# A change to a kernel

A Trainium2 kernel in raw Bass for eight cores. Each change is traced through the code before it is run; then its result is given, and at the end why.

## The inputs

From the reference program:

~~~python
D_MODEL = 1024
BATCH = 2
SEQ = 8192
DEPTH = 1
D_MIX = D_MODEL
CONF_WIDTH = D_MIX // 2
SCONV_WIDTH = D_MIX - CONF_WIDTH
CONF_KERNEL = 31
SCONV_KERNEL = 3
D_IN = 2 * CONF_WIDTH + 3 * SCONV_WIDTH
N_GROUPS = 4
EXPERTS_PER_GROUP = 4
N_EXPERTS = N_GROUPS * EXPERTS_PER_GROUP
TOP_K_IN_GROUP = 2
D_EXPERT = 256
D_PLE = 256
LN_EPS = 1e-5
ALPHA = (2.0 * DEPTH) ** 0.25
BETA = (8.0 * DEPTH) ** -0.25
def setup_inputs(seed: int = 0) -> dict:
    key = jax.random.key(seed)
    ks = jax.random.split(key, 32)
    f32 = jnp.float32
    nrm = lambda k, shape, s: jax.random.normal(k, shape, f32) * s
    L = DEPTH
    return {
        "x": nrm(ks[0], (BATCH, SEQ, D_MODEL), 1.0),
        "p": nrm(ks[1], (DEPTH, BATCH, SEQ, D_PLE), 1.0),
        "ln_in_g": 1.0 + nrm(ks[2], (D_MODEL,), 0.02),
        "ln_in_b": nrm(ks[3], (D_MODEL,), 0.02),
        "w_in": nrm(ks[4], (L, D_MODEL, D_IN), D_MODEL ** -0.5),
        "b_in": nrm(ks[5], (L, D_IN), 0.02),
        "conf_dw_w": nrm(ks[6], (L, CONF_KERNEL, CONF_WIDTH), CONF_KERNEL ** -0.5),
        "conf_dw_b": nrm(ks[7], (L, CONF_WIDTH), 0.02),
        "conf_ln_g": 1.0 + nrm(ks[8], (L, CONF_WIDTH), 0.02),
        "conf_ln_b": nrm(ks[9], (L, CONF_WIDTH), 0.02),
        "sc_w": nrm(ks[10], (L, SCONV_KERNEL, SCONV_WIDTH), SCONV_KERNEL ** -0.5),
        "sc_b": nrm(ks[11], (L, SCONV_WIDTH), 0.02),
        "w_out": nrm(ks[12], (L, D_MIX, D_MODEL), BETA * D_MIX ** -0.5),
        "b_out": nrm(ks[13], (L, D_MODEL), 0.02),
        "ln1_g": 1.0 + nrm(ks[14], (L, D_MODEL), 0.02),
        "ln1_b": nrm(ks[15], (L, D_MODEL), 0.02),
        "w_rg": nrm(ks[16], (L, D_MODEL, N_GROUPS), D_MODEL ** -0.5),
        "b_rg": nrm(ks[17], (L, N_GROUPS), 0.01),
        "w_re": nrm(ks[18], (L, D_MODEL, N_EXPERTS), D_MODEL ** -0.5),
        "b_re": nrm(ks[19], (L, N_EXPERTS), 0.01),
        "w_gate": nrm(ks[20], (L, N_EXPERTS, D_MODEL, D_EXPERT), D_MODEL ** -0.5),
        "w_up": nrm(ks[21], (L, N_EXPERTS, D_MODEL, D_EXPERT), D_MODEL ** -0.5),
        "w_down": nrm(ks[22], (L, N_EXPERTS, D_EXPERT, D_MODEL), BETA * D_EXPERT ** -0.5),
        "w_pg": nrm(ks[23], (L, D_MODEL, D_MODEL), D_MODEL ** -0.5),
        "b_pg": nrm(ks[24], (L, D_MODEL), 0.02),
        "w_pp": nrm(ks[25], (L, D_PLE, D_MODEL), BETA * D_PLE ** -0.5),
        "ln2_g": 1.0 + nrm(ks[26], (L, D_MODEL), 0.02),
        "ln2_b": nrm(ks[27], (L, D_MODEL), 0.02),
    }
~~~

## The kernel

This version passes the check below. Parts that the changes do not touch are left out, as marked.

~~~python
import contextlib
import numpy as np
import concourse.bass as bass
import concourse.mybir as mybir
from concourse.bass_utils import run_bass_kernel_spmd
F32 = mybir.dt.float32
I32 = mybir.dt.int32
BF16 = mybir.dt.bfloat16
AF = mybir.ActivationFunctionType
ALU = mybir.AluOpType
AX = mybir.AxisListType
NCORES = 8
SBUF0 = 16512
SBUF_SIZE = 212800
NT = 2048
HALO = 32
D = 1024
DIN = 2560
NE = 16
DE = 256
DPLE = 256
NSLOT = 128
NCLASS = 24
EPS = 1e-5
ALPHA = 2.0 ** 0.25
BIG = 1.0e30
PP_BIN = 0
PP_LNG = 20
PP_LNB = 28
PP_DWW = 36
PP_DWB = 160
PP_CLG = 164
PP_CLB = 168
PP_SCW = 172
PP_SCB = 184
PP_MASK = 188
PP_N = 189
R_LNIG, R_LNIB, R_L1G, R_L1B, R_L2G, R_L2B, R_BOUT, R_BPG, R_CDB = [i * 1024 for i in range(9)]
class SemBook:
    def __init__(self, nc, stack):
        self.nc = nc
        self.stack = stack
        self.by_name = {}
    def __call__(self, name):
        if name not in self.by_name:
            self.by_name[name] = self.nc.alloc_semaphore(name="s_" + name)
        return self.by_name[name]
class Turn:
    def __init__(self, sem):
        self.eng = None
        self.sem = sem
        self.n = 0
    def on(self, eng):
        self.eng = eng
        return self
    def step(self, ins):
        ins.then_inc(self.sem, 1)
        self.n += 1
    def sync(self):
        if self.n:
            self.eng.wait_ge(self.sem, self.n)
class Area:
    def __init__(self, nc, start, end):
        self.nc = nc
        self.at = SBUF0 + start
        self.end = SBUF0 + end
    def __call__(self, name, shape, dtype):
        size = 2 if dtype == BF16 else 4
        for n in shape[1:]:
            size *= n
        t = self.nc.alloc_sbuf_tensor_at(name, shape, dtype, offset=self.at)
        self.at += (size + 31) // 32 * 32
        assert self.at <= self.end, (name, self.at - SBUF0)
        return t
def build_nc():
    nc = bass.Bass("TRN2", target_bir_lowering=False)
    dt_in = lambda n, s: nc.dram_tensor(n, s, F32, kind="ExternalInput").ap()
# ... lines 78 to 95 left out
    out = nc.dram_tensor("out", [NT, D], F32, kind="ExternalOutput").ap()
    x1_dram = nc.dram_tensor("x1_spill", [NT, D], F32).ap()
    xh_dram = nc.dram_tensor("xh_spill", [NT + NSLOT, D], BF16).ap()
    y_dram = nc.dram_tensor("y_spill", [NT, D], F32).ap()
    g_dram = nc.dram_tensor("g_spill", [512, 4, 520], BF16).ap()
    flags_dram = nc.dram_tensor("flags_spill", [1, 16], I32).ap()
# ... lines 102 to 106 left out
    with contextlib.ExitStack() as st:
        sm = SemBook(nc, st)
        dve_in_order = Turn(sm("dve_in_order"))
        banks = [st.enter_context(nc.psum_tensor("pb%d" % i, [128, 512], F32)) for i in range(8)]
        def bkb(i):
            return banks[i][:].bitcast(BF16)
# ... lines 113 to 131 left out
        def ppc(c, n=1):
            return pps[:, c:c + n]
# ... lines 134 to 140 left out
        NRES = 5
# ... lines 142 to 156 left out
        G = one("G", [128, 16, 136], BF16)
# ... lines 158 to 198 left out
        JA = 20
# ... lines 200 to 203 left out
        hs = [slice(0, 512), slice(512, 1024)]
# ... lines 205 to 207 left out
        NSLOTS = 45
        def at_ct(p):
            return 8 * p + 8
        def at_out(g):
            return 8 * (g // 4) + 9 + g % 4
        def at_ln1(g):
            return 8 * (g // 4) + 13 + g % 4 if g < 12 else at_out(g) + 1
        def at_xt(g):
            return at_ln1(g) + 1
        def at_logit(g):
            return at_ln1(g) + 2
        def at_top(p):
            return (20, 28, 37, 40)[p]
        def tiles_at(k, slot_of, n=16):
            return [g for g in range(n) if slot_of(g) == k]
        def nproj(sl):
            return 2 if sl < 4 else 3
# ... lines 225 to 242 left out
        USE = {key: n for n, key in enumerate(use_order)}
        def bank_of(*key):
            return banks[USE[key] % 7]
        def free_sem(*key):
            return sm("bank_free%d" % (USE[key] % 7))
        def slab_cols(sl):
            return (sl * 256, 256) if sl < 4 else (1024 + (sl - 4) * 384, 384)
        def rows_of(dram, g, first=0):
            r0 = first + 512 * (g // 4)
            return dram[r0:r0 + 512, :].rearrange("(u q) d -> q u d", q=4)[g % 4]
# ... lines 253 to 256 left out
        def load_expert(eng, e_, part):
            wgu, wd = wslot[e_ % 12]
            if part == 0:
                eng.dma_start(out=wgu[:, :, 0:256], in_=w_gate[e_].rearrange("(dc p) f -> p dc f", p=128)).then_inc(
                    sm("w_exp%d" % (e_ % 12)), 16)
            elif part == 1:
                eng.dma_start(out=wgu[:, :, 256:512], in_=w_up[e_].rearrange("(dc p) f -> p dc f", p=128)).then_inc(
                    sm("w_exp%d" % (e_ % 12)), 16)
            else:
                eng.dma_start(out=wd[:], in_=w_down[e_].rearrange("(fc p) d -> p fc d", p=128)).then_inc(
                    sm("w_exp%d" % (e_ % 12)), 16)
        def mixer_sync(eng):
            def full(*key):
                eng.wait_ge(sm("bank_full"), USE[key] + 1)
# ... lines 271 to 335 left out
        def mixer_tensor(eng):
            def bank(*key):
                n = USE[key]
                if n >= 7:
                    eng.wait_ge(sm("bank_free%d" % (n % 7)), n // 7)
                return banks[n % 7]
            def transposes(tt):
                for j in range(4):
                    eng.wait_ge(sm("xcb_done"), 4 * tt + j + 1)
                for dc in range(8):
                    b = bank("x", tt, dc)[:].bitcast(BF16)
                    for j in range(4):
                        i_ = eng.transpose(b[:, j * 128:(j + 1) * 128], chunk(xcb[j], dc), idb[:])
                    i_.then_inc(sm("bank_full"), 1)
# ... lines 350 to 356 left out
            for k in range(NSLOTS):
# ... lines 358 to 388 left out
                for g in tiles_at(k, at_out):
# ... lines 390 to 399 left out
                    for h in range(2):
# ... lines 401 to 403 left out
                        for c in range(4):
                            eng.matmul(b[:, :], catA[:, c, qc], wob[:, c, hs[h]], start=False, stop=False)
                        eng.matmul(b[:, :], ones_b[0:33, :], brow_hl[:, hs[h]], start=False, stop=True).then_inc(
                            sm("bank_full"), 1)
                if tt < 4 and sl in (5, 6):
# ... lines 409 to 470 left out
        def mixer_scalar(eng):
            def full(*key):
                eng.wait_ge(sm("bank_full"), USE[key] + 1)
            def taps_of(j0, j1):
                for j in range(j0, j1):
                    i_ = eng.activation(wt_taps[:, :, j], wk[:], AF.Copy, bias=0.0, scale=mask32[:, j:j + 1])
                return i_
            def evacuate(tt):
                if tt >= 2:
                    full("pj", tt - 2, 7, 2)
                for dc in range(0, 8, 2 if tt == 0 else 1):
                    full("x", tt, dc)
                    i_ = eng.activation(xnT[tt % 2][:, dc, :], bank_of("x", tt, dc)[:].bitcast(BF16)[:, 0:512], AF.Identity,
                                        bias=ppc(PP_LNB + dc), scale=ppc(PP_LNG + dc))
                    i_.then_inc(free_sem("x", tt, dc), 1)
                    n = USE["x", tt, dc]
                    eng.wait_ge(sm("bank_free%d" % (n % 7)), n // 7 + 1)
                    eng.sem_inc(sm("xnT_done"), 1)
            eng.wait_ge(sm("xh_stats"), 1)
            eng.activation(rs_in[0:32, 16:17], mv_in[0:32, 16, 1:2], AF.Sqrt, bias=EPS, scale=1.0).then_inc(sm("xh_std"), 1)
            eng.wait_ge(sm("wk_in"), 32)
            taps_of(0, 4)
            eng.wait_ge(sm("x_stats"), 4)
            eng.activation(rs_in[:, 0:4], mv_in[:, 0:4, 1], AF.Sqrt, bias=EPS, scale=1.0).then_inc(sm("x_std"), 1)
            eng.wait_ge(sm("pps_in"), 16)
            full("xh")
# ... lines 497 to 503 left out
            for k in range(NSLOTS):
# ... lines 505 to 509 left out
                if tt < 4:
# ... lines 511 to 515 left out
                    if sl < 4:
                        eng.activation(sv[n % 3][:], bank_of("pj", tt, sl, 1)[:], AF.Sigmoid, bias=ppc(PP_BIN + 2 * i + 1),
                                       scale=1.0).then_inc(free_sem("pj", tt, sl, 1), 1)
                    else:
                        eng.activation(sv[n % 3][:], bank_of("pj", tt, sl, 1)[:], AF.Identity,
                                       bias=ppc(PP_BIN + 8 + 3 * i + 1), scale=1.0).then_inc(free_sem("pj", tt, sl, 1), 1)
                if tt == 0:
                    full("halo", sl)
                    if sl < 4:
                        if i >= 1:
                            eng.wait_ge(sm("glu_h1"), i)
                        eng.activation(htmp[0][:], bank_of("halo", sl)[:, 32:64], AF.Sigmoid, bias=ppc(PP_BIN + 2 * i + 1),
                                       scale=1.0).then_inc(sm("halo_sig"), 1)
                    else:
                        if i >= 1:
                            eng.wait_ge(sm("cv_h1"), i)
                        eng.activation(htmp[2][:], bank_of("halo", sl)[:, 32:64], AF.Identity, bias=ppc(PP_BIN + 8 + 3 * i + 1),
                                       scale=1.0).then_inc(sm("halo_v"), 1)
                for p in tiles_at(k, at_ct, 4):
                    if p >= 1:
                        full("o", 4 * p - 1, 1)
                    for i in range(4):
                        full("ct", p, i)
                        eng.activation(catA[:, i, :], bank_of("ct", p, i)[:], AF.Silu, bias=ppc(PP_CLB + i),
                                       scale=ppc(PP_CLG + i)).then_inc(free_sem("ct", p, i), 1)
                for p in tiles_at(k, at_top, 4):
                    eng.wait_ge(sm("dg_done"), p + 1)
                    eng.activation(exg[:], dg[:], AF.Exp, bias=0.0, scale=1.0).then_inc(sm("exg_done"), 1)
                    eng.wait_ge(sm("e21_in"), p + 1)
                    eng.activation(e21[:], e21[:], AF.Exp, bias=0.0, scale=1.0).then_inc(sm("e21_done"), 1)
                if sl == 5 and 1 <= tt <= 3:
                    g0 = 4 * (tt - 1)
                    eng.wait_ge(sm("mv1_done"), g0 + 4)
                    eng.activation(rs1[:, g0:g0 + 4], mv1[:, g0:g0 + 4, 1], AF.Sqrt, bias=EPS, scale=1.0).then_inc(sm("std1_done"), 4)
                for g in tiles_at(k, at_out):
                    if g >= 12:
                        eng.wait_ge(sm("mv1_done"), g + 1)
                        eng.activation(rs1[:, g:g + 1], mv1[:, g, 1:2], AF.Sqrt, bias=EPS, scale=1.0).then_inc(sm("std1_done"), 1)
                if sl == 5 and tt < 3:
                    g0 = 4 * (tt + 1)
                    eng.wait_ge(sm("x_stats"), g0 + 4)
                    eng.activation(rs_in[:, g0:g0 + 4], mv_in[:, g0:g0 + 4, 1], AF.Sqrt, bias=EPS, scale=1.0).then_inc(sm("x_std"), 1)
                if sl == 7 and tt < 4:
                    eng.wait_ge(sm("c_mv"), 4 * (tt + 1))
                    if tt >= 1:
                        eng.wait_ge(sm("c_norm"), 4 * tt)
                    eng.activation(crs[:], cmv[:, :, 1], AF.Sqrt, bias=EPS, scale=1.0).then_inc(sm("c_std"), 1)
                if sl == 7 and tt < 3:
                    evacuate(tt + 1)
# ... lines 565 to 575 left out
        def mixer_vector(eng):
            own = dve_in_order.on(eng)
            def seq(ins):
                own.step(ins)
                own.sync()
            def full(*key):
                eng.wait_ge(sm("bank_full"), USE[key] + 1)
            def freed(*key):
                n = USE[key]
                eng.wait_ge(sm("bank_free%d" % (n % 7)), n // 7 + 1)
            def x_stats(tt, j):
                g = tt * 4 + j
                eng.wait_ge(sm("rows_in%d" % j), 16 * (tt + 1))
                eng.bn_stats(sth[:, j, 0, :], xt4[:, j, 0:512])
                seq(eng.bn_stats(sth[:, j, 1, :], xt4[:, j, 512:1024]))
                eng.bn_aggr(mv_in[:, g, :], sth[:, j, :, :]).then_inc(sm("x_stats"), 1)
            def x_norm(tt):
                g0 = tt * 4
                eng.wait_ge(sm("x_std"), tt + 1)
                seq(eng.reciprocal(rs_in[:, g0:g0 + 4], rs_in[:, g0:g0 + 4]))
                for j in range(4):
                    g = g0 + j
                    eng.tensor_scalar(xcb[j], two(xt4[:, j, :]), mv_in[:, g, 0:1], rs_in[:, g:g + 1],
                                      ALU.subtract, ALU.mult).then_inc(sm("xcb_done"), 1)
            def taps(o, cv_, w, t_):
                return eng.scalar_tensor_tensor(o, cv_, ppc(w), t_, ALU.mult, ALU.add)
# ... lines 602 to 604 left out
            seq(eng.bn_stats(sth[0:32, 4, 1, :], xth[:, 512:1024]))
            eng.bn_aggr(mv_in[0:32, 16, :], sth[0:32, 4, :, :]).then_inc(sm("xh_stats"), 1)
            for j in range(4):
                x_stats(0, j)
# ... lines 609 to 615 left out
            for dc in range(1, 8, 2):
# ... lines 617 to 619 left out
                eng.tensor_scalar(xnT[0][:, dc, :], bank_of("x", 0, dc)[:].bitcast(BF16)[:, 0:512], ppc(PP_LNG + dc),
                                  ppc(PP_LNB + dc), ALU.mult, ALU.add).then_inc(free_sem("x", 0, dc), 1)
                freed("x", 0, dc)
                eng.sem_inc(sm("xnT_odd"), 1)
# ... lines 624 to 628 left out
            for k in range(NSLOTS):
# ... lines 630 to 641 left out
                if tt < 4 and sl < 4:
# ... lines 643 to 648 left out
                    eng.scalar_tensor_tensor(gl[n % 2][:, :, 8:136], quad(bank_of("pj", tt, sl, 0)[:]), ppc(PP_BIN + 2 * i),
                                             quad(sv[k % 3][:]), ALU.add, ALU.mult).then_inc(free_sem("pj", tt, sl, 0), 1)
                    freed("pj", tt, sl, 0)
                    eng.sem_inc(sm("sv_done"), 1)
                    if tt > 0:
                        eng.sem_inc(sm("glu_done"), 1)
                    else:
                        eng.wait_ge(sm("halo_sig"), i + 1)
                        eng.scalar_tensor_tensor(htmp[1][:], bank_of("halo", sl)[:, 0:32], ppc(PP_BIN + 2 * i), htmp[0][:],
                                                 ALU.add, ALU.mult).then_inc(free_sem("halo", sl), 1)
                        freed("halo", sl)
                        eng.sem_inc(sm("glu_h1"), 1)
# ... lines 661 to 663 left out
                if tt < 4 and sl >= 4:
# ... lines 665 to 670 left out
                    eng.scalar_tensor_tensor(cv[:, i % 2, :, 1:129], quad(bank_of("pj", tt, sl, 0)[:]), ppc(cb_),
                                             quad(sv[k % 3][:]), ALU.add, ALU.mult).then_inc(free_sem("pj", tt, sl, 0), 1)
                    freed("pj", tt, sl, 0)
                    eng.sem_inc(sm("sv_done"), 1)
# ... lines 675 to 698 left out
                if tt < 4 and sl in (5, 6):
                    for i in (2 * (sl - 5), 2 * (sl - 5) + 1):
# ... lines 701 to 705 left out
                        eng.tensor_tensor(cvo[:, :, 128 * i:128 * i + 128].rearrange("p s (r j) -> p r s j", r=4),
                                          bank_of("cv", tt, i)[:].rearrange("p (r s j) -> p r s j", r=4, s=4),
                                          bc_cb[:, 128 * i:128 * i + 128].rearrange("p (r j) -> p r j", r=4).unsqueeze(2).to_broadcast(
                                              [128, 4, 4, 32]), ALU.add).then_inc(free_sem("cv", tt, i), 1)
                    if sl == 6:
                        for i in range(4):
# ... lines 712 to 720 left out
                if k == 7:
                    eng.wait_ge(sm("b_const_in"), 176)
                    for part in (0, 32):
                        seq(eng.scalar_tensor_tensor(brow_f[part:part + 1, :], brow_f2[part:part + 1, :], ALPHA,
                                                     brow_f[part:part + 1, :], ALU.mult, ALU.add))
                        seq(eng.tensor_copy(brow_hl[part:part + 1, :], brow_f[part:part + 1, :]))
                    eng.tensor_tensor(brow_hl[32:33, :], brow_f[32:33, :], brow_hl[32:33, :], ALU.subtract).then_inc(
                        sm("brow_done"), 1)
                    eng.tensor_copy(tri_b[:], tri_f[:]).then_inc(sm("tri_done"), 1)
# ... lines 730 to 734 left out
                for g in tiles_at(k, at_out):
                    own.sync()
                    for h in range(2):
                        full("o", g, h)
                        eng.scalar_tensor_tensor(res[g % NRES][:, hs[h]], res[g % NRES][:, hs[h]], rs_in[:, g:g + 1],
                                                 bank_of("o", g, h)[:], ALU.mult, ALU.add).then_inc(free_sem("o", g, h), 1)
                    freed("o", g, 0)
                    eng.bn_stats(st1[:, g % 4, 0, :], res[g % NRES][:, 0:512])
                    freed("o", g, 1)
                    seq(eng.bn_stats(st1[:, g % 4, 1, :], res[g % NRES][:, 512:1024]))
                    eng.bn_aggr(mv1[:, g, :], st1[:, g % 4, :, :]).then_inc(sm("mv1_done"), 1)
                for g in tiles_at(k, at_ln1):
                    r_ = res[g % NRES]
# ... lines 748 to 754 left out
                    seq(eng.scalar_tensor_tensor(r_[:], r_[:], mv1[:, g, 0:1], bc_g1[:], ALU.subtract, ALU.mult))
                    eng.scalar_tensor_tensor(r_[:], r_[:], rs1[:, g:g + 1], bc_b1[:], ALU.mult, ALU.add).then_inc(
                        sm("x1_done"), 1)
                if tt < 3 and sl < 4:
# ... lines 759 to 761 left out
                for p in tiles_at(k, at_top, 4):
                    lgG = lg[p % 2][:, :, 0:4]
                    lgE4 = lg[p % 2][:, :, 4:20].rearrange("p a (g e) -> p a g e", g=4)
                    seq(eng.tensor_reduce(gmax[:], lgG, AX.X, ALU.max))
                    eng.tensor_tensor(dg[:], lgG, bc4(gmax), ALU.subtract).then_inc(sm("dg_done"), 1)
                    seq(eng.tensor_tensor(eq[:], lgG, bc4(gmax), ALU.is_equal))
                    seq(eng.tensor_tensor(eq[:], eq[:], prio, ALU.mult))
# ... lines 769 to 778 left out
                    seq(eng.tensor_reduce(m2_[:], le[:], AX.X, ALU.max))
                    eng.tensor_tensor(e21[:], m2_[:], m1[:], ALU.subtract).then_inc(sm("e21_in"), 1)
                    seq(eng.tensor_tensor(eq[:], le[:], bc4(m2_), ALU.is_equal))
                    seq(eng.tensor_tensor(eq[:], eq[:], prio, ALU.mult))
# ... lines 783 to 860 left out
            def full(*key):
                eng.wait_ge(sm("bank_full"), USE[key] + 1)
            def load_slab(s):
                c0, ncol = slab_cols(s % 8)
                if s >= 3:
                    b_ = s - 3
                    full("pj", b_ // 8, b_ % 8, nproj(b_ % 8) - 1)
                    if b_ < 8:
                        full("halo", b_)
                eng.dma_start(out=wslab[s % 3][:, :, 0:ncol], in_=w_in_v[:, :, c0:c0 + ncol]).then_inc(
                    sm("w_in%d" % (s % 3)), 16)
# ... lines 872 to 908 left out
        NYB = 3
# ... lines 910 to 912 left out
        PAIRS = [(a, b) for a in range(4) for b in range(a + 1, 4)]
        def expert_of(u):
            return 4 * (u // 12) + PAIRS[(u // 2) % 6][u % 2]
        def y_banks(i):
            return banks[4 + 2 * (i % 2)], banks[5 + 2 * (i % 2)]
        OV_PE, OV_ACT, OV_DVE = 13, 6, 9
        FB_PE, FB_ACT, FB_DVE = 49, 18, 33
        def load_flags(eng, name):
            eng.wait_ge(sm("flags_out"), 16)
            r = eng.alloc_register("fl_" + name)
            eng.reg_load(r, flags_dram[0:1, 0:1])
            return eng.snap(r)
        def experts_tensor(eng):
            def x_tr(i):
                eng.wait_ge(sm("xg_in%d" % (i % 4)), 16 * (i // 4 + 1))
                if i >= 1:
                    eng.wait_ge(sm("xT_done"), i)
                for dc in range(8):
                    i_ = eng.transpose(bkb(0)[:, dc * 128:(dc + 1) * 128], xg[i % 4][:, dc * 128:(dc + 1) * 128], idb[:])
                i_.then_inc(sm("xg_tr"), 1)
            def gate_up(u):
                e_ = expert_of(u)
                eng.wait_ge(sm("w_exp%d" % (e_ % 12)), 48 * (e_ // 12 + 1))
                eng.wait_ge(sm("xT_done"), u // 2 + 1)
                if u >= 2:
                    eng.wait_ge(sm("hid_done"), u - 1)
                if u >= 12 and u % 12 < 2:
                    eng.wait_ge(sm("ov_dve"), OV_DVE * (u // 12))
                for dc in range(8):
                    i_ = eng.matmul(banks[1 + u % 2][:, :], xT[(u // 2) % 2][:, dc, :], wslot[e_ % 12][0][:, dc, :],
                                    start=dc == 0, stop=dc == 7)
                i_.then_inc(sm("gu_done"), 1)
            def h_tr(u):
                eng.wait_ge(sm("hid_done"), u + 1)
                if u >= 1:
                    eng.wait_ge(sm("hT_done"), u)
                for fc in range(2):
                    i_ = eng.transpose(bkb(3)[:, fc * 128:(fc + 1) * 128], hid[u % 2][:, fc * 128:(fc + 1) * 128], idb[:])
                i_.then_inc(sm("h_tr"), 1)
# ... lines 952 to 968 left out
                def ov_gate_up(k):
                    e_ = 4 * g + k
                    if k >= 2:
                        eng.wait_ge(sm("ov_dve"), OV_DVE * g + 2 * (k - 2) + 1)
                    for dc in range(8):
                        i_ = eng.matmul(banks[1 + k % 2][:, :], xTo[:, dc, :], wslot[e_ % 12][0][:, dc, :], start=dc == 0, stop=dc == 7)
                    i_.then_inc(sm("ov_pe"), 1)
# ... lines 976 to 1063 left out
        def experts_scalar(eng):
            def x_copy(i):
                eng.wait_ge(sm("xg_tr"), i + 1)
                if i >= 2:
                    eng.wait_ge(sm("gu_done"), 2 * i - 2)
                eng.copy(xT[i % 2][:], bkb(0).rearrange("p (c t) -> p c t", c=8)).then_inc(sm("xT_done"), 1)
            def y_copy(i):
                eng.wait_ge(sm("down_done"), 2 * i + 2)
                if i >= NYB:
                    eng.wait_ge(sm("y_out%d" % (i % NYB)), 16 * (i // NYB))
                eng.copy(yb[i % NYB][:, 0:512], y_banks(i)[0][:]).then_inc(sm("y0_done"), 1)
# ... lines 1075 to 1077 left out
            for g in range(4):
                for i in range(6 * g, 6 * g + 6):
                    for u in (2 * i, 2 * i + 1):
                        eng.wait_ge(sm("gu_done"), u + 1)
                        if u >= 2:
                            eng.wait_ge(sm("hid_done"), u - 1)
                        eng.activation(sg[u % 2][:], banks[1 + u % 2][:, 0:256], AF.Silu, bias=0.0, scale=1.0).then_inc(
                            sm("silu_done"), 1)
                        if u % 2 == 0 and i + 1 < 6 * g + 6:
# ... lines 1087 to 1094 left out
                with eng.If(((flags >> g) & 1) != 0):
# ... lines 1096 to 1098 left out
                    for k in range(4):
# ... lines 1100 to 1102 left out
                        else:
                            eng.wait_ge(sm("ov_dve"), OV_DVE * g + 2 * (k - 2) + 1)
                        eng.activation(sg[k % 2][:], banks[1 + k % 2][:, 0:256], AF.Silu, bias=0.0, scale=1.0).then_inc(sm("ov_act"), 1)
                    eng.wait_ge(sm("ov_pe"), n + 13)
                    if g >= 1:
# ... lines 1108 to 1112 left out
            with eng.If(((flags >> 4) & 1) != 0):
                eng.wait_ge(sm("yo_out"), 64)
                for s in range(16):
# ... lines 1116 to 1118 left out
                    for e_ in range(NE):
                        eng.wait_ge(sm("fb_pe"), n + 3 * e_ + 2)
                        if e_ >= 1 or s >= 1:
                            eng.wait_ge(sm("fb_dve"), FB_DVE * s + 2 * e_ - 1)
                        eng.activation(sg[0][:], banks[1][:, 0:256], AF.Silu, bias=0.0, scale=1.0).then_inc(sm("fb_act"), 1)
                    eng.wait_ge(sm("fb_pe"), n + FB_PE)
                    eng.wait_ge(sm("fb_dve"), FB_DVE * (s + 1))
# ... lines 1126 to 1129 left out
            def h_copy(u):
                eng.wait_ge(sm("h_tr"), u + 1)
                if u >= 2:
                    eng.wait_ge(sm("down_done"), u - 1)
                eng.tensor_copy(hT[u % 2][:], bkb(3)[:, 0:256].rearrange("p (c t) -> p c t", c=2)).then_inc(sm("hT_done"), 1)
            def y_copy(i):
                eng.wait_ge(sm("down_done"), 2 * i + 2)
                if i >= NYB:
                    eng.wait_ge(sm("y_out%d" % (i % NYB)), 16 * (i // NYB))
                eng.tensor_copy(yb[i % NYB][:, 512:1024], y_banks(i)[1][:]).then_inc(sm("y1_done"), 1)
# ... lines 1140 to 1196 left out
        def experts_gpsimd(eng):
            def gather(i):
                if i >= 4:
                    eng.wait_ge(sm("xg_tr"), i - 3)
                eng.indirect_dma_start(out=xg[i % 4][:, :], out_offset=None, in_=xh_dram[:, :],
                                       in_offset=bass.IndirectOffsetOnAxis(ap=idx[:, i:i + 1], axis=0)).then_inc(
                                           sm("xg_in%d" % (i % 4)), 16)
            def gather_over(g):
                if g >= 1:
                    eng.wait_ge(sm("ov_pe"), OV_PE * g)
                eng.indirect_dma_start(out=xgo[:, :], out_offset=None, in_=xh_dram[:, :],
                                       in_offset=bass.IndirectOffsetOnAxis(ap=idx[:, 24 + g:25 + g], axis=0)).then_inc(
                                           sm("xgo_in"), 16)
            def scatter(i):
                eng.wait_ge(sm("y0_done"), i + 1)
                eng.wait_ge(sm("y1_done"), i + 1)
                eng.indirect_dma_start(out=y_dram[:, :], out_offset=bass.IndirectOffsetOnAxis(ap=idx[:, i:i + 1], axis=0),
                                       in_=yb[i % NYB][:, :], in_offset=None, bounds_check=NT - 1,
                                       oob_is_err=False).then_inc(sm("y_out%d" % (i % NYB)), 16)
            def scatter_over(g):
                eng.wait_ge(sm("ov_act"), OV_ACT * (g + 1))
                eng.wait_ge(sm("ov_dve"), OV_DVE * (g + 1))
                eng.indirect_dma_start(out=y_dram[:, :],
                                       out_offset=bass.IndirectOffsetOnAxis(ap=idx[:, 24 + g:25 + g], axis=0),
                                       in_=ybo[:, :], in_offset=None, bounds_check=NT - 1, oob_is_err=False).then_inc(sm("yo_out"), 16)
            eng.wait_ge(sm("zrow_out"), 16)
            for r_ in range(2):
                eng.wait_ge(sm("xh_out%d" % r_), 16 * 8)
            eng.wait_ge(sm("bank_full"), USE["counts",] + 1)
            eng.wait_ge(sm("idx_done"), 1)
# ... lines 1227 to 1230 left out
            for r_ in range(NRES):
                eng.wait_ge(sm("x1_out%d" % r_), 16 * (4 if r_ == 0 else 3))
            eng.wait_ge(sm("ybo_zero"), 1)
            for i in range(24):
# ... lines 1235 to 1259 left out
            for r_ in range(NYB):
                eng.wait_ge(sm("y_out%d" % r_), 128)
            eng.wait_ge(sm("yo_out"), 64)
            flags = load_flags(eng, "pool")
            with eng.If(((flags >> 4) & 1) != 0):
                eng.wait_ge(sm("ov_pe"), OV_PE * 4)
                def load_again(n):
                    e_ = n % 16
                    wgu, wd = wslot[n % 2]
                    if n >= 2:
                        eng.wait_ge(sm("fb_pe"), FB_PE * ((n - 2) // 16) + 3 * ((n - 2) % 16) + 4)
                    eng.dma_start(out=wgu[:, :, 0:256], in_=w_gate[e_].rearrange("(dc p) f -> p dc f", p=128)).then_inc(
                        sm("fb_w%d" % (n % 2)), 16)
                    eng.dma_start(out=wgu[:, :, 256:512], in_=w_up[e_].rearrange("(dc p) f -> p dc f", p=128)).then_inc(
                        sm("fb_w%d" % (n % 2)), 16)
                    eng.dma_start(out=wd[:], in_=w_down[e_].rearrange("(fc p) d -> p fc d", p=128)).then_inc(
                        sm("fb_w%d" % (n % 2)), 16)
                for s in range(16):
                    if s >= 1:
                        eng.wait_ge(sm("fb_pe"), FB_PE * (s - 1) + 1)
                    eng.dma_start(out=xgo[:], in_=rows_of(xh_dram, s)).then_inc(sm("fb_x"), 16)
                    for e_ in range(NE):
                        load_again(16 * s + e_)
                    eng.wait_ge(sm("fb_act"), FB_ACT * (s + 1))
                    eng.wait_ge(sm("fb_dve"), FB_DVE * (s + 1))
                    eng.dma_start(out=rows_of(y_dram, s), in_=ybo[:]).then_inc(sm("fb_out"), 16)
                eng.wait_ge(sm("fb_out"), 256)
            eng.sem_inc(sm("y_final"), 1)
        early = Area(nc, 79872, 129024)
        p16 = early("p16", [128, 16, DPLE], BF16)
        wpp = early("wpp", [128, 2, D], BF16)
        bc_g2 = early("bc_g2", [128, 1024], F32)
        bc_b2 = early("bc_b2", [128, 1024], F32)
        pT = early("pT", [128, 16, 2, 128], BF16)
        NX1 = NRES
        x1r = [early("x1r%d" % i, [128, 1024], F32) for i in range(NX1)]
        NPP = 12
        pp_ = Area(nc, 129024, 178176)
        ppv = [pp_("ppv%d" % i, [128, 1024], F32) for i in range(NPP)]
        NYR = 12
        yin = Area(nc, 12288, 61440)
        yr = [yin("yr%d" % i, [128, 1024], F32) for i in range(NYR)]
        late = Area(nc, 178176, SBUF_SIZE)
        N3 = 3
        rb = [late("rb%d" % i, [128, 1024], BF16) for i in range(N3)]
        rT = [late("rT%d" % i, [128, 8, 128], BF16) for i in range(N3)]
        gt = [late("gt%d" % i, [128, 1024], F32) for i in range(2)]
        st2 = late("st2", [128, 16, 2, 6], F32)
        mv2 = late("mv2", [128, 16, 2], F32)
        rs2 = late("rs2", [128, 16], F32)
        TURNS = 16 + 11
        def tile_of(turn, late_):
            g = turn - late_
            return g if 0 <= g < 16 else None
        R_, RB, TR, RT, MM, GP, STD2, OB = 1, 2, 3, 4, 5, 6, 6, 10
        def pp_bank(u):
            return banks[u % 6] if u < 2 * NPP else banks[4 + u % 2]
        def last_sync(eng):
            eng.wait_ge(sm("down_done"), 24)
            eng.wait_ge(sm("ov_pe"), OV_PE * 2)
            eng.dma_start(out=bc_g2[:], in_=rows[:, R_L2G:R_L2G + 1024].partition_broadcast(128)).then_inc(sm("c_const_in"), 16)
            eng.dma_start(out=bc_b2[:], in_=rows[:, R_L2B:R_L2B + 1024].partition_broadcast(128)).then_inc(sm("c_const_in"), 16)
            for r_ in range(NRES):
                eng.wait_ge(sm("x1_out%d" % r_), 16 * (4 if r_ == 0 else 3))
            for g in range(NX1):
                eng.dma_start(out=x1r[g][:, :], in_=x1_dram[g * 128:(g + 1) * 128, :]).then_inc(sm("res_in%d" % g), 16)
            eng.wait_ge(sm("y_final"), 1)
            for turn in range(TURNS):
                g = tile_of(turn, 0)
                if g is not None:
                    gr = slice(g * 128, (g + 1) * 128)
                    if g >= NYR:
                        eng.wait_ge(sm("out_done%d" % (g - NYR)), 16)
                    if g >= 4:
                        eng.wait_ge(sm("r_done"), g - 3)
                    eng.dma_start(out=yr[g % NYR][:, :], in_=y_dram[gr, :]).then_inc(sm("rows_in%d" % (g % 4)), 16)
                    if g >= NX1:
                        eng.wait_ge(sm("r_done"), g - NX1 + 1)
                        eng.dma_start(out=x1r[g % NX1][:, :], in_=x1_dram[gr, :]).then_inc(sm("res_in%d" % (g % NX1)), 16)
                g = tile_of(turn, OB)
                if g is not None:
                    eng.wait_ge(sm("ob_done"), g + 1)
                    eng.dma_start(out=out[g * 128:(g + 1) * 128, :], in_=yr[g % NYR][:, :]).then_inc(
                        sm("out_done%d" % min(g, 4)), 16)
            for k in range(5):
                eng.wait_ge(sm("out_done%d" % k), 16 if k < 4 else 192)
        def last_tensor(eng):
            def p_times(u):
                g, h = divmod(u, 2)
                if 6 <= u < 2 * NPP:
                    eng.wait_ge(sm("pp_even" if u % 2 == 0 else "pp_odd"), u // 2 - 2)
                if u == 2 * NPP:
                    eng.wait_ge(sm("pp_even"), NPP)
                    eng.wait_ge(sm("pp_odd"), NPP)
# ... lines 1354 to 1375 left out
            for turn in range(TURNS):
# ... lines 1377 to 1385 left out
                if g is not None:
# ... lines 1387 to 1390 left out
                    for h in range(2):
# ... lines 1392 to 1394 left out
                        for dc in range(8):
                            eng.matmul(b[:, :], rT[g % N3][:, dc, :], wob[:, dc, hs[h]], start=dc == 0, stop=False)
                        eng.matmul(b[:, :], ones_b[0:1, :], brow_b[0:1, hs[h]], start=False, stop=True).then_inc(
                            sm("rg_done"), 1)
                g = tile_of(turn, GP)
                if g is not None and g < 16 - NPP:
                    p_times(2 * (g + NPP))
                    p_times(2 * (g + NPP) + 1)
        def last_scalar(eng):
            for u in range(0, 2 * NPP, 2):
                eng.wait_ge(sm("pp_mm"), u + 1)
                eng.copy(ppv[u // 2][:, hs[0]], pp_bank(u)[:]).then_inc(sm("pp_even"), 1)
            for turn in range(TURNS):
                g = tile_of(turn, RB)
                if g is not None:
                    eng.wait_ge(sm("r_done"), g + 1)
                    if g >= N3:
                        eng.wait_ge(sm("r_tr"), g - N3 + 1)
                    eng.copy(rb[g % N3][:], yr[g % NYR][:]).then_inc(sm("rb_done"), 1)
                g = tile_of(turn, RT)
                if g is not None:
                    eng.wait_ge(sm("r_tr"), g + 1)
                    if g >= N3:
                        eng.wait_ge(sm("rg_done"), 2 * (g - N3) + 2)
                    eng.copy(rT[g % N3][:], bkb(6 + g % 2).rearrange("p (c t) -> p c t", c=8)).then_inc(sm("rT_done"), 1)
                g = tile_of(turn, MM)
                if g is not None:
                    for h in range(2):
                        eng.wait_ge(sm("rg_done"), 2 * g + h + 1)
                        if g >= 2:
                            eng.wait_ge(sm("gp_done"), 2 * (g - 2) + h + 1)
                            eng.wait_ge(sm("add_done"), 2 * (g - 2) + h + 1)
                        eng.activation(gt[g % 2][:, hs[h]], banks[2 * (g % 2) + h][:], AF.Sigmoid, bias=0.0, scale=1.0).then_inc(
                            sm("gate_done"), 1)
                g = tile_of(turn, GP)
                if g is not None and g < 16 - NPP:
                    for h in range(2):
                        u = 2 * (g + NPP) + h
                        eng.wait_ge(sm("pp_mm"), u + 1)
                        eng.wait_ge(sm("gp_done"), 2 * g + h + 1)
                        eng.copy(ppv[g][:, hs[h]], pp_bank(u)[:]).then_inc(sm("pp_late"), 1)
                g = tile_of(turn, STD2)
                if g is not None and g % 4 == 3:
                    eng.wait_ge(sm("mv2_done"), g + 1)
                    eng.activation(rs2[:, g - 3:g + 1], mv2[:, g - 3:g + 1, 1], AF.Sqrt, bias=EPS, scale=1.0).then_inc(sm("std2_done"), 1)
        def last_vector(eng):
            own = dve_in_order.on(eng)
            for q in range(4):
                eng.wait_ge(sm("p_tr"), q + 1)
                eng.tensor_copy(pT[:, 4 * q:4 * q + 4, :, :].rearrange("p g c t -> p (g c t)"), bkb(6 + q % 2)[:, :]).then_inc(sm("pT_done"), 1)
            for u in range(1, 2 * NPP, 2):
                eng.wait_ge(sm("pp_mm"), u + 1)
                eng.tensor_copy(ppv[u // 2][:, hs[1]], pp_bank(u)[:]).then_inc(sm("pp_odd"), 1)
            eng.wait_ge(sm("c_const_in"), 32)
            for turn in range(TURNS):
                g = tile_of(turn, R_)
                if g is not None:
                    r_ = yr[g % NYR]
                    eng.wait_ge(sm("res_in%d" % (g % NX1)), 16 * (g // NX1 + (5 if g % NX1 == 0 else 4)))
                    eng.wait_ge(sm("rows_in%d" % (g % 4)), 64 + 16 * (g // 4 + 1))
                    eng.scalar_tensor_tensor(r_[:], x1r[g % NX1][:], ALPHA, r_[:], ALU.mult, ALU.add).then_inc(sm("r_done"), 1)
                g = tile_of(turn, GP)
                if g is not None:
                    r_ = yr[g % NYR]
                    for h in range(2):
                        eng.wait_ge(sm("gate_done"), 2 * g + h + 1)
                        if g < NPP:
                            eng.wait_ge(sm("pp_even" if h == 0 else "pp_odd"), g + 1)
                        else:
                            eng.wait_ge(sm("pp_late"), 2 * (g - NPP) + h + 1)
                        eng.tensor_tensor(gt[g % 2][:, hs[h]], gt[g % 2][:, hs[h]], ppv[g % NPP][:, hs[h]], ALU.mult).then_inc(
                            sm("gp_done"), 1)
                    eng.wait_ge(sm("rb_done"), g + 1)
                    for h in range(2):
                        eng.wait_ge(sm("gp_done"), 2 * g + h + 1)
                        eng.tensor_tensor(r_[:, hs[h]], r_[:, hs[h]], gt[g % 2][:, hs[h]], ALU.add).then_inc(sm("add_done"), 1)
                    for h in range(2):
                        eng.wait_ge(sm("add_done"), 2 * g + h + 1)
                        i_ = eng.bn_stats(st2[:, g, h, :], r_[:, hs[h]])
                    own.step(i_)
                    own.sync()
                    eng.bn_aggr(mv2[:, g, :], st2[:, g, :, :]).then_inc(sm("mv2_done"), 1)
                g = tile_of(turn, OB)
                if g is not None:
                    r_ = yr[g % NYR]
                    if g % 4 == 0:
                        eng.wait_ge(sm("std2_done"), g // 4 + 1)
                        own.step(eng.reciprocal(rs2[:, g:g + 4], rs2[:, g:g + 4]))
                        own.sync()
                    own.step(eng.scalar_tensor_tensor(r_[:], r_[:], mv2[:, g, 0:1], bc_g2[:], ALU.subtract, ALU.mult))
                    own.sync()
                    eng.scalar_tensor_tensor(r_[:], r_[:], rs2[:, g:g + 1], bc_b2[:], ALU.mult, ALU.add).then_inc(sm("ob_done"), 1)
        with nc.Block() as block:
            @block.sync
            def _(eng):
                mixer_sync(eng)
                last_sync(eng)
            @block.tensor
            def _(eng):
                mixer_tensor(eng)
                experts_tensor(eng)
                last_tensor(eng)
            @block.scalar
            def _(eng):
                mixer_scalar(eng)
                experts_scalar(eng)
                last_scalar(eng)
            @block.vector
            def _(eng):
                mixer_vector(eng)
                experts_vector(eng)
                last_vector(eng)
            @block.gpsimd
            def _(eng):
                mixer_gpsimd(eng)
                experts_gpsimd(eng)
    return nc
_NC_CACHE = {}
def _prep_inputs(inp):
    f = lambda a: np.ascontiguousarray(np.asarray(a, dtype=np.float32))
    x = f(inp["x"])
    p = f(inp["p"])[0]
    w_in = f(inp["w_in"])[0]
    b_in = f(inp["b_in"])[0]
    perm = []
    for i in range(4):
        perm += list(range(i * 128, (i + 1) * 128)) + list(range(512 + i * 128, 512 + (i + 1) * 128))
    for i in range(4):
        perm += list(range(1536 + i * 128, 1536 + (i + 1) * 128))
# ... lines 1524 to 1550 left out
    shared = {
# ... lines 1552 to 1556 left out
        "wrow": wrow.reshape(128, 576), "mask": np.tile(np.eye(32, dtype=np.float32), (4, 1)),
# ... lines 1558 to 1579 left out
def kernel(**inputs):
    if "nc" not in _NC_CACHE:
        _NC_CACHE["nc"] = build_nc()
    nc = _NC_CACHE["nc"]
    maps = _prep_inputs(inputs)
    res = run_bass_kernel_spmd(nc, maps, core_ids=list(range(NCORES)))
    outs = [np.asarray(r["out"], dtype=np.float32) for r in res.results]
    full = np.stack(outs, axis=0).reshape(2, 4 * NT, D)
    return full
~~~

## The check

Each version is built for the chip and then run in the instruction-level simulator with its race detector on. The run must end, and the outputs must be finite and agree with the reference within bounds. A version can fail by a data race, a semaphore race, a deadlock, NaN or inf, wrong values, a read of memory that it has not written, or a refusal by the build. The simulator fills memory that was never written with NaN and refuses most reads of bytes that still belong to an earlier tile.

## Change 1, to the kernel above

~~~diff
--- before.py
+++ after.py
@@ -1296,22 +1296,26 @@
         NPP = 12
         pp_ = Area(nc, 129024, 178176)
         ppv = [pp_("ppv%d" % i, [128, 1024], F32) for i in range(NPP)]
-        NYR = 12
+        NYR = 14
         yin = Area(nc, 12288, 61440)
-        yr = [yin("yr%d" % i, [128, 1024], F32) for i in range(NYR)]
+        yr = [yin("yr%d" % i, [128, 1024], F32) for i in range(12)]
         late = Area(nc, 178176, SBUF_SIZE)
+        yr += [late("yr%d" % i, [128, 1024], F32) for i in range(12, NYR)]
         N3 = 3
         rb = [late("rb%d" % i, [128, 1024], BF16) for i in range(N3)]
         rT = [late("rT%d" % i, [128, 8, 128], BF16) for i in range(N3)]
         gt = [late("gt%d" % i, [128, 1024], F32) for i in range(2)]
-        st2 = late("st2", [128, 16, 2, 6], F32)
-        mv2 = late("mv2", [128, 16, 2], F32)
+        sq = late("sq", [128, 1024], BF16)
+        sum2 = late("sum2", [128, 16], F32)
+        nm2 = late("nm2", [128, 16], F32)
+        nm32 = late("nm32", [128, 16], F32)
+        var2 = late("var2", [128, 16], F32)
         rs2 = late("rs2", [128, 16], F32)
-        TURNS = 16 + 11
+        TURNS = 16 + 12
         def tile_of(turn, late_):
             g = turn - late_
             return g if 0 <= g < 16 else None
-        R_, RB, TR, RT, MM, GP, STD2, OB = 1, 2, 3, 4, 5, 6, 6, 10
+        R_, RB, TR, RT, MM, GP, SUM, NM, SQ, OB = 1, 2, 3, 4, 5, 6, 6, 7, 7, 11
         def pp_bank(u):
             return banks[u % 6] if u < 2 * NPP else banks[4 + u % 2]
         def last_sync(eng):
@@ -1433,10 +1437,22 @@
                         eng.wait_ge(sm("pp_mm"), u + 1)
                         eng.wait_ge(sm("gp_done"), 2 * g + h + 1)
                         eng.copy(ppv[g][:, hs[h]], pp_bank(u)[:]).then_inc(sm("pp_late"), 1)
-                g = tile_of(turn, STD2)
-                if g is not None and g % 4 == 3:
-                    eng.wait_ge(sm("mv2_done"), g + 1)
-                    eng.activation(rs2[:, g - 3:g + 1], mv2[:, g - 3:g + 1, 1], AF.Sqrt, bias=EPS, scale=1.0).then_inc(sm("std2_done"), 1)
+                g = tile_of(turn, SUM)
+                if g is not None:
+                    eng.wait_ge(sm("add_done"), 2 * g + 2)
+                    if g >= 1:
+                        eng.wait_ge(sm("sq_done"), 2 * g)
+                    eng.activation(sq[:], yr[g % NYR][:], AF.Identity, bias=0.0, scale=1.0, accum_out=sum2[:, g:g + 1]).then_inc(
+                        sm("sq_done"), 1)
+                g = tile_of(turn, SQ)
+                if g is not None:
+                    eng.wait_ge(sm("nm_done"), g + 1)
+                    eng.wait_ge(sm("sq_done"), 2 * g + 1)
+                    eng.activation(sq[:], yr[g % NYR][:], AF.Square, bias=nm32[:, g:g + 1], scale=2.0 ** -5,
+                                   accum_out=var2[:, g:g + 1]).then_inc(sm("sq_done"), 1)
+                    if g % 4 == 3:
+                        eng.wait_ge(sm("sq_done"), 2 * g + 2)
+                        eng.activation(rs2[:, g - 3:g + 1], var2[:, g - 3:g + 1], AF.Sqrt, bias=EPS, scale=1.0).then_inc(sm("std2_done"), 1)
         def last_vector(eng):
             own = dve_in_order.on(eng)
             for q in range(4):
@@ -1468,12 +1484,11 @@
                     for h in range(2):
                         eng.wait_ge(sm("gp_done"), 2 * g + h + 1)
                         eng.tensor_tensor(r_[:, hs[h]], r_[:, hs[h]], gt[g % 2][:, hs[h]], ALU.add).then_inc(sm("add_done"), 1)
-                    for h in range(2):
-                        eng.wait_ge(sm("add_done"), 2 * g + h + 1)
-                        i_ = eng.bn_stats(st2[:, g, h, :], r_[:, hs[h]])
-                    own.step(i_)
-                    own.sync()
-                    eng.bn_aggr(mv2[:, g, :], st2[:, g, :, :]).then_inc(sm("mv2_done"), 1)
+                g = tile_of(turn, NM)
+                if g is not None:
+                    eng.wait_ge(sm("sq_done"), 2 * g + 1)
+                    eng.tensor_scalar(nm2[:, g:g + 1], sum2[:, g:g + 1], -1.0 / 1024, None, ALU.mult)
+                    eng.tensor_scalar(nm32[:, g:g + 1], sum2[:, g:g + 1], -1.0 / 32768, None, ALU.mult).then_inc(sm("nm_done"), 1)
                 g = tile_of(turn, OB)
                 if g is not None:
                     r_ = yr[g % NYR]
@@ -1481,7 +1496,7 @@
                         eng.wait_ge(sm("std2_done"), g // 4 + 1)
                         own.step(eng.reciprocal(rs2[:, g:g + 4], rs2[:, g:g + 4]))
                         own.sync()
-                    own.step(eng.scalar_tensor_tensor(r_[:], r_[:], mv2[:, g, 0:1], bc_g2[:], ALU.subtract, ALU.mult))
+                    own.step(eng.scalar_tensor_tensor(r_[:], r_[:], nm2[:, g:g + 1], bc_g2[:], ALU.add, ALU.mult))
                     own.sync()
                     eng.scalar_tensor_tensor(r_[:], r_[:], rs2[:, g:g + 1], bc_b2[:], ALU.mult, ALU.add).then_inc(sm("ob_done"), 1)
         with nc.Block() as block:
~~~

### Trace

1. The diff, hunk by hunk.
 - `NYR` goes 12 to 14. Slots 0 to 11 stay in `yin`; `yr12` and `yr13` are placed first in `late`, so `rb`, `rT` and `gt` move up.
 - `st2` and `mv2` go; `sq`, `sum2`, `nm2`, `nm32` and `var2` come. `TURNS` goes 27 to 28. `STD2` is replaced by `SUM` 6, `NM` 7, `SQ` 7, and `OB` goes 10 to 11.
 - `last_scalar`: the Sqrt block is replaced by an Identity pass with an accumulator, a Square pass with an accumulator, and a Sqrt over `var2`. Semaphores are `add_done`, `sq_done`, `nm_done`, `std2_done`.
 - `last_vector`, GP part: `bn_stats` and `bn_aggr` with `mv2_done` are replaced by two `tensor_scalar` on `sum2`.
 - `last_vector`, OB part: the scalar `mv2[:, g, 0:1]` with subtract becomes `nm2[:, g:g+1]` with add.

2. Does `late` still hold its tiles? It spans 178176 to 212800, which is 34624 bytes. The new contents are 8192 for two `yr`, 6144 for `rb`, 6144 for `rT`, 8192 for `gt`, 2048 for `sq` and 5 × 64 = 320 for the small ones. That is 31040, so 3584 bytes are left and the assert `self.at <= self.end` holds.

3. Are the moved bytes free when first written? `yr12` is written by the DMA at sync turn 12, which comes after `eng.wait_ge(sm("y_final"), 1)` and `r_done` at 9. `rb[0]` is written after `r_done` at 1, which follows `rows_in0` of a load that sync issued after `y_final`. The same chain precedes `sq` and `sum2`. The full list of what earlier phases kept there is in left-out lines, but their expert output is waited for before `y_final`.

4. Ring of 14. Tile 14 waits `out_done0` at 16 and tile 15 waits `out_done1` at 16. Sync issues the stores of tiles 0 and 1 at turns 11 and 12, before the loads at turns 14 and 15. Slots 0 to 3 of `out_done%d` each have one store, so 16 is exact for them. At turn 27 `OB` gives g = 16, so the last tile goes at turn 26 and `TURNS` covers it. The final waits on `out_done` (16, and 192 for the twelve tiles 4 to 15) stay right.

5. Operands. `sq` is BF16 in SBUF and `sum2` and `var2` are F32; the ScalarE page of the Trainium skill says an ACTIVATE takes pointer or immediate bias and scale and can give an accumulator output. The variance is sum((x/32 − sum/32768)²) = sum((x − mean)²)/1024, since 2^-5 is 1/32 and `nm32` is −mean/32. `nm2` is −mean and is added in OB. The arithmetic is therefore right, and `sum2` is written by SUM before NM reads it.

6. Removed waits. `mv2_done` was incremented by the removed `bn_aggr` and waited on by the removed Sqrt; both are gone together in the printed lines. `std2_done` is still raised once for each four tiles and OB waits `g // 4 + 1`, which agrees.

7. Counting `sq_done`. The printed increments are the Identity activation in SUM and the Square activation in SQ, one each per tile, both on the scalar queue. The waits intend the order SUM 0, SQ 0, SUM 1, SQ 1: SUM g wants 2g, SQ g wants 2g + 1, NM g wants 2g + 1, and the Sqrt wants 2g + 2. Does the queue's issue order match that? The loop has to be run by hand.

8. Scalar turn 6. `tile_of(6, SUM)` is 0. It waits `add_done` at 2, which vector turn 6 supplies through the GP part of tile 0: `gate_done` 1 and 2 come from scalar turn 5 and `rb_done` 1 from scalar turn 2. As g = 0 the `if g >= 1` wait is skipped. The Identity runs and `sq_done` becomes 1. `tile_of(6, SQ)` is 6 − 7 = −1, so None, and no Square is issued.

9. Scalar turn 7. The earlier blocks of the turn serve RB tile 6, RT tile 3, MM tile 2 and the GP copy of tile 1. Then SUM has g = 7 − 6 = 1. It waits `add_done` at 4, which vector turn 7 gives. Next comes `eng.wait_ge(sm("sq_done"), 2 * g)`, that is `sq_done` at 2. The value is 1, from SUM 0 only. The second increment must be the Square of tile 0, whose g = `tile_of(7, SQ)` = 0. That block stands after the SUM block in the same turn, so it is later in the scalar queue's own program. The PSUM page of the Trainium skill says ScalarE's queue is strict FIFO, so the Square cannot run ahead of the wait.

10. Could another engine raise `sq_done`? In the printed lines no other instruction increments it: vector only waits on it in NM, and sync and the printed parts of the other engines do not name it. The diff introduces the name beside a new buffer `sq`; the left-out lines are not guessed at. Scalar therefore stops at turn 7 for ever.

11. What the others do then. Vector turn 7 passes NM 0, since `sq_done` is 1, and raises `nm_done` to 1, which nothing consumes because the Square is never issued. At turn 8 vector serves tile 7 in R_ and tile 2 in GP, whose `gate_done` 5 and 6 were raised at scalar turn 7 before the stop. NM 1 then waits `sq_done` at 3 and vector stops too. Sync waits for `r_done` or `ob_done`, which come no more.

12. Remaining places. The first `tensor_scalar` of NM, which writes `nm2`, has no increment of its own, and OB's `nm2` read relies on a later one from the same engine through `nm_done`, scalar and `std2_done`. OB for tile 0 needs `std2_done` at 1, after the Square of tile 3, so that read is never reached. Before the stop, the Identity of tile 0 reads `yr0` after `add_done` at 2, and vector does not write that tile again before OB, so no race is seen there. `sq` has only one writer issued up to the stop.

13. Weighing. Space, ring, arithmetic and operand kinds close. One fault is certain on every schedule: at scalar turn 7 SUM of tile 1 waits for `sq_done` at 2, while the only instruction that can supply it is the Square of tile 0, next on the same queue. The forecast is a hang in the last phase, with no output stored.

Verdict before the run: it deadlocks (chance of passing: 3 in 100).

### Result

The version deadlocked.

~~~text
DeadlockException: Deadlock detected!
simulate(): machine quiescent with 5 timeline(s) still parked — deadlock:
  Core 0: ACT waits for an instruction of its own.
  The program has branches, so an instruction said to be still to come may never run.
  Core 0: ACT is stuck at I-11865 (EventSemaphore, just before kernel.py:1445): s_sq_done (Sem245) is 1 and must be >= 2. ACT I-11866 (Activation, kernel.py:1445) would add 1, but comes 1 instruction after this wait, on the same engine; 30 more instructions would add to it.
  Core 0: DVE is stuck at I-15642 (EventSemaphore, just before kernel.py:1490): s_sq_done (Sem245) is 1 and must be >= 3. ACT I-11866 (Activation, kernel.py:1445) would add 1, but comes 1 instruction after I-11865, where ACT is stuck; 30 more instructions would add to it.
  Core 0: PE is stuck at I-9689 (EventSemaphore, just before kernel.py:1387): s_rb_done (Sem213) is 6 and must be >= 7. ACT I-11872 (TensorCopy, kernel.py:1417) would add 1, but comes 7 instructions after I-11865, where ACT is stuck; 9 more instructions would add to it.
  Core 0: SP is stuck at I-523 (EventSemaphore, just before kernel.py:1346): s_ob_done (Sem142) is 0 and must be >= 1. DVE I-15701 (TensorScalarPtr, kernel.py:1501) would add 1, but comes 59 instructions after I-15642, where DVE is stuck; 15 more instructions would add to it.
  ... the rest is left out
~~~

## Trying a fix

Step 9 found this fault: ACT's wait at I-11865, `s_sq_done` 1 against 2, is SUM of tile 1, and its supplier I-11866 is the Square of tile 0. A repair that keeps the counts must issue SQ of tile g before SUM of tile g + 1, as the counts assume.

~~~diff
--- before.py
+++ after.py
@@ -1438,11 +1438,4 @@
                         eng.wait_ge(sm("gp_done"), 2 * g + h + 1)
                         eng.copy(ppv[g][:, hs[h]], pp_bank(u)[:]).then_inc(sm("pp_late"), 1)
-                g = tile_of(turn, SUM)
-                if g is not None:
-                    eng.wait_ge(sm("add_done"), 2 * g + 2)
-                    if g >= 1:
-                        eng.wait_ge(sm("sq_done"), 2 * g)
-                    eng.activation(sq[:], yr[g % NYR][:], AF.Identity, bias=0.0, scale=1.0, accum_out=sum2[:, g:g + 1]).then_inc(
-                        sm("sq_done"), 1)
                 g = tile_of(turn, SQ)
                 if g is not None:
@@ -1454,4 +1447,11 @@
                         eng.wait_ge(sm("sq_done"), 2 * g + 2)
                         eng.activation(rs2[:, g - 3:g + 1], var2[:, g - 3:g + 1], AF.Sqrt, bias=EPS, scale=1.0).then_inc(sm("std2_done"), 1)
+                g = tile_of(turn, SUM)
+                if g is not None:
+                    eng.wait_ge(sm("add_done"), 2 * g + 2)
+                    if g >= 1:
+                        eng.wait_ge(sm("sq_done"), 2 * g)
+                    eng.activation(sq[:], yr[g % NYR][:], AF.Identity, bias=0.0, scale=1.0, accum_out=sum2[:, g:g + 1]).then_inc(
+                        sm("sq_done"), 1)
         def last_vector(eng):
             own = dve_in_order.on(eng)
~~~

Turn 7 now issues the Square of tile 0, then SUM of tile 1. The Square needs `nm_done` at 1 from vector turn 7, whose printed waits need scalar work only up to turn 6, so no cycle forms. Every `sq_done` count then matches the issue order, and OB of tile 0 at turn 11 follows the Sqrt of turn 10. The remaining risk is `late`, now filled 9600 bytes further than before, over bytes whose earlier users are left out. Chance of passing: 86 in 100.

The patched version passed the check.

The run confirms that the reordering ends the deadlock and that the fuller `late` passes; the patched version was not run on a chip. It cures the fault, adds no wait and gives up no part of the change; no other printed place needs mending. The try calls "I-11866 [...] the Square of tile 0": it is the Identity of tile 1, behind its own wait, and the Square is issued later.

## Why change 1 failed

A sequencer that waits in program order cannot reach an increment that it issues later; the message and the code give this rule. Before the change the Sqrt of this phase waited only for `mv2_done`, which the vector queue raised, so scalar never waited there for itself. A chip would hang too: the debugging page of the Trainium skill names an unsatisfiable semaphore wait as a cause of hangs. The hang on a chip is not run.

The trace in hindsight. Step 9 decided it, with step 8 giving the count of 1 and step 10 excluding another supplier in the printed lines. Two steps hold a false detail that leaves the verdict standing. Step 9 gives RB tile 6 at scalar turn 7; RB is 2, so it is tile 5, which agrees with `s_rb_done` at 6 in the message. Step 13 calls the Square of tile 0 the only possible supplier and next on the queue; next is the Identity of tile 1, which would also add 1 but stands behind the same wait, and the Square follows it. The first run settles that no left-out line raises `sq_done` early enough, which step 10 had left to printed lines: one increment done, the one named and 30 more make 32 for 16 tiles. Step 3 rested partly on left-out lines about earlier use of the bytes, and the first run stopped before `yr12` was loaded. The patched version ran through the whole ring and passed, which bears step 3 out under the check, and with it the counts of step 4 and the arithmetic of step 5.

To carry over. When two passes on one engine share a counting semaphore and are skewed by turns, list that engine's instructions in program order up to the first turns in which both passes run, and check that each of its waits on that semaphore can be met by increments that the engine issues before the wait or that another engine can still reach.
